# A change to a kernel

A Trainium2 kernel in raw Bass. Each change is traced through the code before it is run; then its result is given, and at the end why.

## The inputs

From the reference program:

~~~python
D_MODEL = 1024
BATCH = 1
SEQ = 512
DEPTH = 2
N_META = 16
HG_HEADS = 8
HG_KDIM = 128
HG_VDIM = 128
HG_WIDTH = HG_HEADS * HG_VDIM
HG_QK_WIDTH = HG_HEADS * HG_KDIM
CHUNK = 16
AT_HEADS = 8
AT_HEAD_DIM = 64
AT_WIDTH = AT_HEADS * 2 * AT_HEAD_DIM
MIX_WIDTH = HG_WIDTH + AT_WIDTH
Q_BLOCK = 128
ROPE_THETA = 10000.0
NORM_EPS = 1e-6
F_FLOOR = 1e-30
IN_COLS = (HG_QK_WIDTH, HG_QK_WIDTH, HG_QK_WIDTH, HG_WIDTH, HG_WIDTH,
           AT_WIDTH, AT_WIDTH, AT_WIDTH, AT_WIDTH)
IN_WIDTH = 9216
kernel_name = "hymba_hgrn2_diffattn_encoder"
_drawn_inputs = setup_inputs
def setup_inputs(seed: int = 0) -> dict:
    key = jax.random.key(seed)
    ks = jax.random.split(key, 10)
    f32 = jnp.float32
    return {
        "x": jax.random.normal(ks[0], (BATCH, SEQ, D_MODEL), f32),
        "meta_tokens": jax.random.normal(ks[1], (N_META, D_MODEL), f32),
        "norm_g": 1.0 + 0.02 * jax.random.normal(ks[2], (DEPTH, D_MODEL), f32),
        "w_in": jax.random.normal(ks[3], (DEPTH, D_MODEL, IN_WIDTH), f32) * D_MODEL ** -0.5,
        "hg_lb_logits": jax.random.normal(ks[4], (DEPTH, 2, HG_QK_WIDTH), f32),
        "hg_norm_g": 1.0 + 0.02 * jax.random.normal(ks[5], (DEPTH, HG_VDIM), f32),
        "diff_lambda": 0.1 * jax.random.normal(ks[6], (DEPTH, 4, AT_HEAD_DIM), f32),
        "diff_subln_g": 1.0 + 0.02 * jax.random.normal(ks[7], (DEPTH, 2 * AT_HEAD_DIM), f32),
        "w_out": jax.random.normal(ks[8], (DEPTH, MIX_WIDTH, D_MODEL), f32) * MIX_WIDTH ** -0.5,
        "final_norm_g": 1.0 + 0.02 * jax.random.normal(ks[9], (D_MODEL,), f32),
    }
def setup_inputs(seed=0):
    import zlib
    import numpy as np
    out = dict(_drawn_inputs(seed))
    spreads = {}
    factors = {'hg_norm_g': 4.737, 'diff_subln_g': 6.23, 'final_norm_g': 2.855}
    for name, (base, spread) in spreads.items():
        noise = np.random.default_rng([zlib.crc32(name.encode()), seed]).standard_normal(out[name].shape)
        drawn = base * np.exp(spread * noise) if base else spread * noise
        out[name] = jnp.asarray(drawn.astype(out[name].dtype))
    for name, factor in factors.items():
        out[name] = (out[name] * factor).astype(out[name].dtype)
    return out
~~~

## The kernel

This version passes the check below. Parts that the changes do not touch are left out, as marked.

~~~python
import math
from contextlib import ExitStack
import concourse.bass as bass
import numpy as np
from concourse import mybir
P = 128
DEPTH = 2
D_MODEL = 1024
N_META = 16
SEQ = 512
T = N_META + SEQ
HALF = T // 2
HG_HEADS = 8
AT_HEADS = 8
AT_HEAD_DIM = 64
HEADS = HG_HEADS + AT_HEADS
KT = D_MODEL // P
IN_TILES = 9216 // P
OUT_TILES = D_MODEL // P
NORM_EPS = 1e-6
F_FLOOR = 1e-30
ROPE_THETA = 10000.0
N_CHUNKS = SEQ // P
LEVELS = 8
META_LEVELS = 5
HG_TILES = ("zf", "zb", "q", "v", "g")
AT_TILES = ("aq", "ak", "av", "ag")
STAGE_USE = {"zf": 0, "zb": 1, "g": 2, "aq": 0, "ak": 1, "ag": 2}
TOTALS_AT = {}
_at = 0
for _m in (2, 4, 8, 16, 32, 64, 128):
    TOTALS_AT[_m] = _at
    _at += T // _m
TOTALS = _at
def layer_units():
    units = []
    for c in range(HEADS):
        units += [(what, c, i, c - 1) for i, what in enumerate(HG_TILES if c < HG_HEADS else AT_TILES)]
        if c == HG_HEADS + 1:
            units += [("outA", c, j, c - 1) for j in range(OUT_TILES)]
    return units + [("outB", HEADS, j, HEADS - 1) for j in range(OUT_TILES)]
UNITS = layer_units()
LAYER_UNITS = len(UNITS)
FIRST_UNIT = {c: next(i for i, u in enumerate(UNITS) if u[1] == c and u[0] != "outA") for c in range(HEADS)}
OUT_A_END = max(i for i, u in enumerate(UNITS) if u[0] == "outA") + 1
OUT_B = LAYER_UNITS - OUT_TILES
HG_STEPS = 2 + LEVELS + 3
AT_STEPS = 2 * 6 + 1
EARLY_K = KT - 1
EARLY_FED = EARLY_K + 4
def steps_of(c):
    return HG_STEPS if c < HG_HEADS else AT_STEPS
def fed_units(c):
    fed = [i for i, u in enumerate(UNITS) if u[3] == c]
    return fed[0], fed[-1] + 1
def pieces_by(c, s):
    if s < 0:
        return 0
    first, last = fed_units(c)
    pieces = EARLY_FED if c == HEADS - 1 else (last - first) * KT
    return (s + 1) * pieces // steps_of(c)
def units_after(c, s):
    first, _ = fed_units(c)
    if c == HEADS - 1:
        return range(0)
    return range(first + pieces_by(c, s - 2) // KT, first + pieces_by(c, s - 1) // KT)
def encoder_trunk(nc, x_t, w_units, norm_g, lb_logits, hg_gain, lambdas, at_gain, final_g,
                  level_masks, identity, rope, out_t):
    f32 = mybir.dt.float32
    f32r = mybir.dt.float32r
    i32 = mybir.dt.int32
    ALU = mybir.AluOpType
    ACT = mybir.ActivationFunctionType
    X = mybir.AxisListType.X
    N_RAW = 2
    N_CUT = 3
    ctx = ExitStack()
    with ctx:
        def sb(name, shape, dt=f32):
            return ctx.enter_context(nc.sbuf_tensor(name, shape, dt))
        def sem(name):
            return ctx.enter_context(nc.semaphore(name))
# ... lines 83 to 89 left out
        w_lo = sb("w_lo", [P, N_CUT, KT, P], f32r)
        masks = sb("masks", [P, LEVELS, P], i32)
        ident = sb("ident", [P, P])
        ones = sb("ones", [P, P])
# ... lines 94 to 131 left out
        proj = [ctx.enter_context(nc.psum_tensor(f"proj{i}", [P, 2, 512], f32)) for i in range(2)]
        pair = ctx.enter_context(nc.psum_tensor("pair", [P, 2, 512], f32))
        main = ctx.enter_context(nc.psum_tensor("main", [P, 512], f32))
        meta = ctx.enter_context(nc.psum_tensor("meta", [P, 512], f32))
# ... lines 136 to 148 left out
        level_read = sem("level_read")
        meta_read = sem("meta_read")
        v_turned = sem("v_turned")
        v_ready = sem("v_ready")
        k_turned = sem("k_turned")
        k_ready = sem("k_ready")
        kv_done = sem("kv_done")
        states_ready = sem("states_ready")
        o_done = sem("o_done")
        sq_ready = sem("sq_ready")
# ... lines 159 to 164 left out
        root_ready = sem("root_ready")
        mixed = sem("mixed")
        mix_hi_ready = sem("mix_hi_ready")
        mix_lo_ready = sem("mix_lo_ready")
# ... lines 169 to 188 left out
        def chunk(c):
            return slice(N_META + c * P, N_META + (c + 1) * P)
        def evac_count(t):
            return t // 2 + 1
        def two(ap):
            return ap.rearrange("p (h n) -> p h n", h=2)
        def block_half(x, m, half):
            first = 0 if m < N_META else N_META
            return x[:, :, first:T].rearrange("p a (b h m) -> p a b h m", h=2, m=m)[:, :, :, half, :]
        def block_totals(a, m, half):
            n = (T if m <= N_META else SEQ) // m
            skip = 1 if m == N_META else 0
            src = gate_f[:, a, 0:T] if m == 1 else \
                totals[:, a, TOTALS_AT[m] + skip:TOTALS_AT[m] + n]
            return src.rearrange("p a (b h) -> p a b h", h=2)[:, :, :, half]
        def u_out(k):
            if k < 4:
                return decay[:, k, N_META:T]
            return qkk[:, (k - 4) // 2, (k - 4) % 2, N_META:T]
        block = ctx.enter_context(nc.Block())
        @block.sync
# ... lines 210 to 228 left out
        def _(pool):
# ... lines 230 to 233 left out
            def cut_low(u):
                pool.wait_ge(hi_cut, u + 1)
                pool.tensor_tensor(w_lo[:, u % N_CUT, :, :], w_raw[:, u % N_RAW, :, :],
                                   w_hi[:, u % N_CUT, :, :].bitcast(f32), ALU.subtract)\
                    .then_inc(lo_cut, 1)
            def set_decay(l, c):
                g = l * HG_HEADS + c
                if g > 0:
                    pool.wait_ge(qk_ready, 10 * g)
                pool.memset(decay[:, 1, :], 1.0).then_inc(decay_set, 1)
                pool.memset(decay[:, 3, :], 1.0).then_inc(decay_set, 1)
            def invert_rms(n):
                pool.wait_ge(sq_ready, n + 1)
                if n > 0:
                    pool.wait_ge(o_scaled, n)
                pool.tensor_scalar(o_inv[:, :], o_sums[:, :], P * NORM_EPS, None, ALU.add)\
                    .then_inc(pool_step, 1)
                pool.wait_ge(pool_step, n + 1)
                pool.tensor_tensor(o_inv[:, :], o_inv[:, :], minus_half[:, :], ALU.pow)\
                    .then_inc(o_inv_ready, 1)
            def cut_mixed(n):
                pool.wait_ge(mix_hi_ready, n + 1)
                pool.tensor_tensor(mix_lo[:, n % 8, :], mixed_t[:, :],
                                   mix_hi[:, n % 8, :].bitcast(f32), ALU.subtract)\
                    .then_inc(mix_lo_ready, 1)
            for u in range(N_CUT):
                cut_low(u)
            for l in range(DEPTH):
                base = l * LAYER_UNITS
                def follow(units):
                    for i in units:
                        if base + i + N_CUT < DEPTH * LAYER_UNITS:
                            cut_low(base + i + N_CUT)
                follow(range(len(HG_TILES)))
                set_decay(l, 0)
                for c in range(HEADS):
                    n = l * HEADS + c
                    for s in range(steps_of(c)):
                        if s == 3 and c > 0:
                            cut_mixed(n - 1)
                        follow(units_after(c, s))
                    follow(units_after(c, steps_of(c)))
                    if c + 1 < HG_HEADS:
                        set_decay(l, c + 1)
                    invert_rms(n)
                cut_mixed(l * HEADS + HEADS - 1)
                follow(range(OUT_B, LAYER_UNITS))
        @block.scalar
        def _(act):
            own = [0]
            def step(ins):
                own[0] += 1
                ins.then_inc(act_step, 1)
                return own[0]
            def cut_high(u):
                act.wait_ge(raw_in[u % N_RAW], 16 * (u // N_RAW + 1))
                if u >= N_CUT:
                    act.wait_ge(unit_done, u - N_CUT + 1)
                act.activation(w_hi[:, u % N_CUT, :, :], w_raw[:, u % N_RAW, :, :], ACT.Copy)\
                    .then_inc(hi_cut, 1)
            def square_h(n, k):
                if n == 0:
                    act.wait_ge(x_in, 16 * (KT + 1))
                else:
                    t = (n - 1) * LAYER_UNITS + OUT_B + k
                    act.wait_ge(evacuated[t % 2], evac_count(t))
                if k >= 4:
                    act.wait_ge(h_sq_summed, n * KT + k - 4 + 1)
                act.activation(decay[:, k % 4, :], h[:, k, :], ACT.Square).then_inc(h_sq, 1)
            def root():
                act.activation(two(sq[:, :]), pair[:, :, both], ACT.Sqrt, bias=eps_count[:, :])\
                    .then_inc(root_ready, 1)
            def set_decay(l, c):
                g = l * HG_HEADS + c
                act.wait_ge(stage_read, 3 * (l * HEADS + c) + 2)
                if g > 0:
                    act.wait_ge(qk_ready, 10 * g)
                act.activation(decay[:, 0:4:2, :], gate_f[:, 0:2, :], ACT.Copy).then_inc(decay_set, 1)
            def cut_u(l):
                act.wait_ge(h_sq_summed, (l + 1) * KT)
                root()
                if l == DEPTH:
                    return
                for k in range(KT):
                    act.wait_ge(u_ready, l * KT + k + 1)
                    act.activation(u_hi[:, k, :], qk_dec[:, (k % 4) // 2, k % 2, :], ACT.Copy)\
                        .then_inc(u_hi_ready, 1)
            def evacuate(l, i):
                what, c, j, _ = UNITS[i]
                t = l * LAYER_UNITS + i
                src = proj[t % 2][:, :, both]
                if what in ("outA", "outB"):
                    act.wait_ge(unit_done, t + 1)
                else:
                    act.wait_ge(unit_done, t + 1)
                    use = (l * HEADS + c) * 3 + STAGE_USE.get(what, 0)
                    if what not in ("q", "v", "av") and use >= 2:
                        act.wait_ge(stage_read, use - 1)
                    a, b = two(stage[:, use % 2, 0, :]), two(stage[:, use % 2, 1, :])
                    done = evacuated[t % 2]
                    if what in ("zf", "zb"):
                        step(act.activation(a, src, ACT.Sigmoid))
                        act.activation(b, src, ACT.Sigmoid, scale=-1.0).then_inc(done, 1)
                    elif what == "q":
                        act.activation(two(qkk[:, c % 2, 0, :]), src, ACT.Copy).then_inc(done, 1)
                    elif what in ("v", "av"):
                        act.activation(two(v_t[:, :]), src, ACT.Copy).then_inc(done, 1)
                    elif what in ("g", "ag"):
                        if what == "g":
                            step(act.activation(a, src, ACT.Sigmoid))
                        else:
                            step(act.activation(a, src, ACT.Tanh, scale=0.5))
                        act.activation(b, src, ACT.Copy).then_inc(done, 1)
                    else:
                        act.activation(a, src, ACT.Copy,
                                       scale=AT_HEAD_DIM ** -0.5 if what == "aq" else 1.0)\
                            .then_inc(done, 1)
                if t + N_CUT < DEPTH * LAYER_UNITS:
                    cut_high(t + N_CUT)
            def copy_v(n):
                act.wait_ge(v_turned, n + 1)
                step(act.activation(v_main[:, :, :], main[:, :].rearrange("p (c n) -> p c n", c=4), ACT.Copy))
                act.activation(v_meta[:, :], meta[0:N_META, 0:P], ACT.Copy).then_inc(v_ready, 1)
            def hgrn(l, c, s):
                n, g = l * HEADS + c, l * HG_HEADS + c
                if s == 0:
                    copy_v(n)
                if s == LEVELS + 2:
                    act.wait_ge(k_turned, 2 * g + 1)
                    act.activation(cols[:, 0:4, :], pair[:, 0, :].rearrange("p (c n) -> p c n", c=4),
                                   ACT.Copy).then_inc(k_ready, 1)
                    act.wait_ge(k_turned, 2 * g + 2)
                    step(act.activation(cols[:, 4:7, :],
                                        pair[:, 1, 0:3 * P].rearrange("p (c n) -> p c n", c=3), ACT.Copy))
                    act.activation(cols[0:N_META, 7, :], meta[0:N_META, 0:P], ACT.Copy)\
                        .then_inc(k_ready, 1)
                if s == HG_STEPS - 1:
                    if n > 0:
                        act.wait_ge(o_turned, n)
                    act.wait_ge(o_done, g + 1)
                    step(act.activation(o_rows[:, 0:N_CHUNKS, :],
                                        main[:, :].rearrange("p (c n) -> p c n", c=4), ACT.Copy))
                    act.activation(o_rows[0:N_META, N_CHUNKS, :], meta[0:N_META, 0:P], ACT.Copy)\
                        .then_inc(o_taken, 1)
                    act.wait_ge(o_taken, n + 1)
                    for j in range(N_CHUNKS + 1):
                        rows = P if j < N_CHUNKS else N_META
                        ins = act.activation(o_sq[0:rows, j, :], o_rows[0:rows, j, :], ACT.Square,
                                             accum_out=o_sums[0:rows, j:j + 1])
                        if j < N_CHUNKS:
                            step(ins)
                        else:
                            ins.then_inc(sq_ready, 1)
            def attend(l, c, s):
                n, a = l * HEADS + c, l * AT_HEADS + c - HG_HEADS
                i, comp = s // 2, s % 2
                if s == 0:
                    copy_v(n)
                if i < 5:
                    rows = P if i < 4 else N_META
                    if comp == 0 and i >= 2:
                        act.wait_ge(p_ready, a * 5 + i - 1)
                    act.wait_ge(max_ready, a * 10 + 2 * i + comp + 1)
                    act.activation(two(decay[0:rows, 2 * (i % 2) + comp, :]), pair[0:rows, :, both],
                                   ACT.Exp, bias=neg_max[0:rows, i % 2, comp:comp + 1],
                                   accum_out=row_sum[0:rows, i % 2, comp:comp + 1]).then_inc(exp_done, 1)
                if comp == 0 and 2 <= i < 7:
                    j = i - 2
                    rows = P if j < 4 else N_META
                    if j == 0:
                        act.wait_ge(o_turned, n)
                    act.wait_ge(pv_done, a * 5 + j + 1)
                    inv = row_inv[0:rows, j % 2, 0:1]
                    act.activation(o_rows[0:rows, j, :], meta[0:rows, 0:P], ACT.Copy, scale=inv)\
                        .then_inc(pv_read if j < 4 else o_taken, 1)
                    if j < 4:
                        act.wait_ge(pv_read, a * 4 + j + 1)
                    else:
                        act.wait_ge(o_taken, n + 1)
                    act.activation(o_sq[0:rows, j, :], o_rows[0:rows, j, :], ACT.Square,
                                   accum_out=o_sums[0:rows, j:j + 1]).then_inc(act_step if j < 4 else sq_ready, 1)
                    if j < 4:
                        own[0] += 1
                if comp == 1 and 1 <= i < 6:
                    j = i - 1
                    rows = P if j < 4 else N_META
                    act.wait_ge(p_turned, a * 5 + j + 1)
                    step(act.activation(cols[:, 0:4, 0:rows],
                                        main[:, :].rearrange("p (c n) -> p c n", c=4)[:, :, 0:rows],
                                        ACT.Copy))
                    act.activation(cols[0:N_META, 4, 0:rows], meta[0:N_META, 0:rows], ACT.Copy)\
                        .then_inc(pt_ready, 1)
            def round_mixed(l, c):
                n = l * HEADS + c
                if c >= HG_HEADS:
                    act.wait_ge(unit_done, l * LAYER_UNITS + OUT_A_END)
                act.wait_ge(mixed, n + 1)
                act.activation(mix_hi[:, c % 8, :], mixed_t[:, :], ACT.Copy).then_inc(mix_hi_ready, 1)
            act.wait_ge(ones_set, 4)
            for u in range(N_RAW):
                cut_high(u)
            for k in range(KT):
                square_h(0, k)
            for u in range(N_RAW, N_CUT):
                cut_high(u)
            for l in range(DEPTH):
                cut_u(l)
                if l == 0:
                    act.wait_ge(lb_max, 1)
                    act.activation(lb_work[:, 0:2, :], lb_work[:, 0:2, :], ACT.Exp).then_inc(lb_exp, 1)
                    act.wait_ge(lb_max, 2)
                    act.activation(lam_sum[:, :, :], lam_sum[:, :, :], ACT.Exp).then_inc(lb_exp, 1)
                for i in range(len(HG_TILES)):
                    evacuate(l, i)
                set_decay(l, 0)
                for c in range(HEADS):
                    for s in range(steps_of(c)):
                        (hgrn if c < HG_HEADS else attend)(l, c, s)
                        if s == 3 and c > 0:
                            round_mixed(l, c - 1)
                        for i in units_after(c, s):
                            evacuate(l, i)
                    for i in units_after(c, steps_of(c)):
                        evacuate(l, i)
                    if c + 1 < HG_HEADS:
                        set_decay(l, c + 1)
                round_mixed(l, HEADS - 1)
                for i in range(OUT_B, LAYER_UNITS):
                    evacuate(l, i)
                    square_h(l + 1, i - OUT_B)
            cut_u(DEPTH)
        @block.vector
        def _(dve):
            own = [0]
            def step(ins):
                own[0] += 1
                ins.then_inc(dve_step, 1)
                return own[0]
            def after(w):
                dve.wait_ge(dve_step, w)
            def prepare_lower_bounds():
# ... lines 475 to 511 left out
            def inverse_rms(roots):
                dve.wait_ge(root_ready, roots)
                return step(dve.reciprocal(sq[:, :], sq[:, :]))
            def norm_u(l):
                after(inverse_rms(l + 1))
# ... lines 517 to 529 left out
            def norm_out():
                after(inverse_rms(DEPTH + 1))
                for k in range(KT):
                    dve.scalar_tensor_tensor(u_out(k), h[:, k, N_META:T], g_final[:, k:k + 1],
                                             sq[:, N_META:T], ALU.mult, ALU.mult).then_inc(out_ready, 1)
            def follow(l, i):
                what, c, j, _ = UNITS[i]
                t = l * LAYER_UNITS + i
                n = l * HEADS + c
                if what in ("outA", "outB"):
                    dve.wait_ge(unit_done, t + 1)
                    dve.tensor_tensor(two(h[:, j, :]), two(h[:, j, :]), proj[t % 2][:, :, both], ALU.add)\
                        .then_inc(evacuated[t % 2], 1)
                    return
                if what in ("q", "v", "av"):
                    return
                use = n * 3 + STAGE_USE[what]
                dve.wait_ge(evacuated[t % 2], evac_count(t))
                if use:
                    dve.wait_ge(stage_read, use)
                a, b = stage[:, use % 2, 0, :], stage[:, use % 2, 1, :]
                if what in ("zf", "zb"):
                    d = 0 if what == "zf" else 1
                    row = d * HG_HEADS + c
                    oml = one_minus_lb[:, l, row:row + 1]
                    w = step(dve.tensor_scalar(a, a, oml, lb[:, l, row:row + 1], ALU.mult, ALU.add))
                    step(dve.tensor_scalar(qkk[:, c % 2, 1 + d, :], b, oml, None, ALU.mult))
                    after(w)
                    if d == 0:
                        step(dve.tensor_scalar(gate_f[:, 2, :], a, F_FLOOR, None, ALU.max))
                    dve.tensor_scalar(gate_f[:, d, :], a, F_FLOOR, None, ALU.max)\
                        .then_inc(stage_read, 1)
                elif what == "g":
                    dve.tensor_tensor(gates[:, c % 2, :], a, b, ALU.mult).then_inc(stage_read, 1)
                elif what == "ag":
                    dve.scalar_tensor_tensor(gates[:, c % 2, :], a, 1.0, b, ALU.add, ALU.mult)\
                        .then_inc(stage_read, 1)
                else:
                    d = 0 if what == "aq" else 1
                    w1 = step(dve.stream_shuffle(b, a, [r ^ 1 for r in range(32)]))
                    step(dve.tensor_tensor(gate_f[:, 0, :], a, cos_sin[:, 0, :], ALU.mult))
                    after(w1)
                    w = step(dve.tensor_tensor(gate_f[:, 1, :], b, cos_sin[:, 1, :], ALU.mult))
                    after(w)
                    dve.tensor_tensor(qkk[:, c % 2, d, :], gate_f[:, 0, :], gate_f[:, 1, :], ALU.add)\
                        .then_inc(stage_read, 1)
            def copy_level(g, lv):
                dve.wait_ge(level_done, g * LEVELS + lv + 1)
                src = pair[:, lv % 2, :].rearrange("p (c n) -> p c n", c=N_CHUNKS)
                if lv == 0:
                    dve.tensor_copy(score[:, :, :], src).then_inc(level_read, 1)
                else:
                    dve.wait_ge(level_read, g * LEVELS + lv)
                    mask = masks[:, lv, :].unsqueeze(1).to_broadcast([P, N_CHUNKS, P])
                    dve.copy_predicated(score[:, :, :], mask, src).then_inc(level_read, 1)
            def copy_meta_levels(g):
                dve.wait_ge(level_done, g * LEVELS + META_LEVELS)
                w = step(dve.tensor_copy(score_meta[:, :], meta[0:N_META, 0:N_META]))
                for lv in range(1, META_LEVELS):
                    after(w)
                    ins = dve.copy_predicated(score_meta[:, :], masks[0:N_META, lv, 0:N_META],
                                              meta[0:N_META, lv * N_META:(lv + 1) * N_META])
                    if lv < META_LEVELS - 1:
                        w = step(ins)
                    else:
                        ins.then_inc(meta_read, 1)
            last_decay = {}
            def level_products(g, c, lv):
                m = 2 ** (lv - 1)
                qkk_c, dst = qkk[:, c % 2, :, :], qk_dec[:, lv % 2, :, :]
                if lv == 1:
                    dve.wait_ge(decay_set, 3 * (g + 1))
                if lv >= 2:
                    dve.wait_ge(level_done, g * LEVELS + lv - 1)
                    after(last_decay["second"])
                step(dve.tensor_tensor(block_half(dst, m, 1), block_half(qkk_c[:, 0:3:2, :], m, 1),
                                       block_half(decay[:, 0:2, :], m, 1), ALU.mult))
                if lv >= 2:
                    after(last_decay["first"])
                dve.tensor_tensor(block_half(dst, m, 0), block_half(qkk_c[:, 0:2, :], m, 0),
                                  block_half(decay[:, 2:4, :], m, 0), ALU.mult).then_inc(qk_ready, 1)
                if lv >= 2:
                    after(last_decay["totals"])
                first = 0 if m < N_META else N_META
                n_pairs = (T - first) // (2 * m)
                out_at = TOTALS_AT[2 * m]
                last_decay["totals"] = step(dve.tensor_tensor(
                    totals[:, :, out_at:out_at + n_pairs],
                    block_totals(slice(0, 3), m, 0), block_totals(slice(0, 3), m, 1), ALU.mult))
                def spread(a, half):
                    t = block_totals(a, m, half)
                    return t.unsqueeze(3).to_broadcast([P, 2, n_pairs, m])
                second = block_half(decay[:, 0:2, :], m, 1)
                last_decay["second"] = step(dve.tensor_tensor(second, second, spread(slice(0, 2), 0), ALU.mult))
                firsts = block_half(decay[:, 2:4, :], m, 0)
                last_decay["first"] = step(dve.tensor_tensor(firsts, firsts, spread(slice(1, 3), 1), ALU.mult))
            def chain_states(g):
# ... lines 627 to 631 left out
                for j in range(3):
# ... lines 633 to 643 left out
                    else:
                        ins.then_inc(states_ready, 1)
            def scale_output(n):
                dve.wait_ge(o_inv_ready, n + 1)
                rows = o_rows[:, 0:N_CHUNKS, :]
                step(dve.tensor_tensor(rows, rows, o_inv[:, 0:N_CHUNKS].unsqueeze(2)
                                       .to_broadcast([P, N_CHUNKS, P]), ALU.mult))
                rows = o_rows[0:N_META, N_CHUNKS, :]
                dve.tensor_scalar(rows, rows, o_inv[0:N_META, N_CHUNKS:N_CHUNKS + 1], None, ALU.mult)\
                    .then_inc(o_scaled, 1)
            def gate_output(l, c):
                n = l * HEADS + c
                gain = g_hg[:, l:l + 1] if c < HG_HEADS else g_at[:, l:l + 1]
                dve.wait_ge(o_turned, n + 1)
                dve.wait_ge(stage_read, 3 * n + 3)
                if n > 0:
                    dve.wait_ge(mix_lo_ready, n)
                step(dve.scalar_tensor_tensor(mixed_t[:, 0:N_META], meta[:, 0:N_META], gain,
                                              gates[:, c % 2, 0:N_META], ALU.mult, ALU.mult))
                dve.scalar_tensor_tensor(mixed_t[:, N_META:T], main[:, :], gain,
                                         gates[:, c % 2, N_META:T], ALU.mult, ALU.mult).then_inc(mixed, 1)
            def hgrn(l, c, s):
                n, g = l * HEADS + c, l * HG_HEADS + c
                if s == 0:
                    dve.wait_ge(stage_read, 3 * n + 2)
                    if c > 0:
                        dve.wait_ge(o_done, g)
                    dve.tensor_tensor(qk_dec[:, 0, 1, :], qkk[:, c % 2, 1, :], qkk[:, c % 2, 2, :],
                                      ALU.add).then_inc(qk_ready, 1)
                elif s == 1:
                    level_products(g, c, 1)
                    if c > 0:
                        scale_output(n - 1)
                elif s == 2:
                    if c > 0:
                        gate_output(l, c - 1)
                elif s <= LEVELS:
                    level_products(g, c, s - 1)
                    copy_level(g, s - 3)
                    if s - 3 == META_LEVELS - 1:
                        copy_meta_levels(g)
                elif s == LEVELS + 1:
                    dve.wait_ge(level_done, g * LEVELS + 7)
                    after(last_decay["first"])
                    dve.tensor_tensor(qk_dec[:, 0, :, :], qkk[:, c % 2, 0:3:2, :], decay[:, 0:2, :],
                                      ALU.mult).then_inc(qk_ready, 1)
                    copy_level(g, LEVELS - 2)
                elif s == LEVELS + 2:
                    copy_level(g, LEVELS - 1)
                    dve.tensor_tensor(qk_dec[:, 1, :, :], qkk[:, c % 2, 0:2, :], decay[:, 2:4, :],
                                      ALU.mult).then_inc(qk_ready, 1)
                elif s == LEVELS + 3:
                    chain_states(g)
            def row_max(a, i, comp):
                rows = P if i < 4 else N_META
                dve.wait_ge(s_done, a * 10 + 2 * i + comp + 1)
                dve.tensor_reduce(neg_max[0:rows, i % 2, comp:comp + 1], pair[0:rows, :, both],
                                  axis=mybir.AxisListType.XY, op=ALU.max, negate=True)\
                    .then_inc(max_ready, 1)
            def attend(l, c, s):
                a = l * AT_HEADS + c - HG_HEADS
                i, comp = s // 2, s % 2
                if s == 1:
                    scale_output(l * HEADS + c - 1)
                elif s == 2:
                    gate_output(l, c - 1)
                if i < 5:
                    row_max(a, i, comp)
                if comp == 0 and 1 <= i < 6:
                    j = i - 1
                    r = slice(0, P if j < 4 else N_META)
                    dve.wait_ge(exp_done, a * 10 + 2 * j + 2)
                    w = step(dve.reciprocal(row_inv[r, j % 2, :], row_sum[r, j % 2, :]))
                    after(w)
                    w = step(dve.scalar_tensor_tensor(row_inv[r, j % 2, 1:2], row_inv[r, j % 2, 1:2],
                                                      lam[r, l:l + 1], row_sum[r, j % 2, 0:1],
                                                      ALU.mult, ALU.mult))
                    if j >= 2:
                        dve.wait_ge(p_turned, a * 5 + j - 1)
                    after(w)
                    e0, e1 = decay[r, 2 * (j % 2), :], decay[r, 2 * (j % 2) + 1, :]
                    dve.scalar_tensor_tensor(qk_dec[r, j % 2, 0, :], e1, row_inv[r, j % 2, 1:2], e0,
                                             ALU.mult, ALU.add).then_inc(p_ready, 1)
            prepare = True
            for l in range(DEPTH):
                if prepare:
                    dve.wait_ge(x_in, 16 * (KT + 1))
                    w = step(dve.tensor_scalar(g_in[:, :, :], g_in[:, :, :], math.sqrt(D_MODEL), None,
                                               ALU.mult))
                    after(w)
# ... lines 734 to 746 left out
                scale_output(l * HEADS + HEADS - 1)
                gate_output(l, HEADS - 1)
                for i in range(OUT_B, LAYER_UNITS):
                    follow(l, i)
            norm_out()
        @block.tensor
        def _(pe):
            def piece(l, i, k):
# ... lines 755 to 768 left out
                for w, x, p in ((wh, hi, 0), (wh, lo, 1), (wl, hi, 2)):
                    for n, cols_n in enumerate(halves):
                        ins = pe.matmul(proj[t % 2][:, n, both], w, x[:, k, cols_n],
                                        start=(k == 0 and p == 0), stop=(k == KT - 1 and p == 2))
                if k == KT - 1:
                    ins.then_inc(unit_done, 1)
            def feed(l, c, s):
                first, _ = fed_units(c)
                in_unit = EARLY_K if c == HEADS - 1 else KT
                for q in range(pieces_by(c, s - 1), pieces_by(c, s)):
                    piece(l, first + q // in_unit, q % in_unit)
            def sum_squares(n, k):
                if n == 0 and k == 0:
                    pe.wait_ge(ones_set, 4)
                pe.wait_ge(h_sq, n * KT + k + 1)
                for b, cols_n in enumerate(halves):
                    ins = pe.matmul(pair[:, b, both], ones[:, :], decay[:, k % 4, cols_n],
                                    start=(k == 0), stop=(k == KT - 1))
                ins.then_inc(h_sq_summed, 1)
            def turn_v(l, c):
                if l == 0 and c == 0:
                    pe.wait_ge(consts_in, 16 * 8)
                t = l * LAYER_UNITS + FIRST_UNIT[c] + (3 if c < HG_HEADS else 2)
                pe.wait_ge(evacuated[t % 2], evac_count(t))
                if l * HEADS + c > 0:
                    pe.wait_ge(o_taken, l * HEADS + c)
                for j in range(N_CHUNKS):
                    pe.transpose(main[:, j * P:(j + 1) * P], v_t[:, chunk(j)], ident[:, :])
                pe.transpose(meta[0:N_META, 0:P], v_t[:, 0:N_META], ident[:, :]).then_inc(v_turned, 1)
            def level(g, c, lv):
                pe.wait_ge(qk_ready, g * 10 + lv + 1)
                if lv >= 2:
                    pe.wait_ge(level_read, g * LEVELS + lv - 1)
                q = qkk[:, c % 2, 0, :] if lv == 0 else qk_dec[:, lv % 2, 0, :]
                k = qk_dec[:, lv % 2, 1, :]
                if lv < META_LEVELS:
                    pe.matmul(meta[0:N_META, lv * N_META:(lv + 1) * N_META], k[:, 0:N_META],
                              q[:, 0:N_META], start=True, stop=True)
                for j in range(N_CHUNKS):
                    ins = pe.matmul(pair[:, lv % 2, j * P:(j + 1) * P], k[:, chunk(j)], q[:, chunk(j)],
                                    start=True, stop=True)
                ins.then_inc(level_done, 1)
            def turn_output(n):
                pe.wait_ge(o_scaled, n + 1)
                for j in range(N_CHUNKS):
                    pe.transpose(main[:, j * P:(j + 1) * P], o_rows[:, j, :], ident[:, :])
                pe.transpose(meta[:, 0:N_META], o_rows[0:N_META, N_CHUNKS, :], ident[0:N_META, 0:N_META])\
                    .then_inc(o_turned, 1)
            def hgrn(l, c, s):
                n, g = l * HEADS + c, l * HG_HEADS + c
                if s == 0:
                    turn_v(l, c)
                elif s == 1:
                    pe.wait_ge(v_ready, n + 1)
                    if c > 0:
                        turn_output(n - 1)
                elif s < LEVELS + 2:
                    if s == 2 and c > 0:
                        pe.wait_ge(mixed, n)
                        pe.wait_ge(states_ready, g)
                    level(g, c, s - 2)
                elif s == LEVELS + 2:
                    pe.wait_ge(qk_ready, g * 10 + 9)
                    pe.wait_ge(level_read, g * LEVELS + 7)
                    for j in range(N_CHUNKS):
                        ins = pe.transpose(pair[:, 0, j * P:(j + 1) * P], qk_dec[:, 0, 1, chunk(j)],
                                           ident[:, :])
                    ins.then_inc(k_turned, 1)
                    pe.wait_ge(qk_ready, g * 10 + 10)
                    pe.wait_ge(level_read, g * LEVELS + 8)
                    pe.wait_ge(meta_read, g + 1)
                    for j in range(N_CHUNKS - 1):
                        pe.transpose(pair[:, 1, j * P:(j + 1) * P], qk_dec[:, 1, 1, chunk(j)], ident[:, :])
                    pe.transpose(meta[0:N_META, 0:P], qk_dec[:, 1, 1, 0:N_META], ident[:, :])\
                        .then_inc(k_turned, 1)
                elif s == LEVELS + 3:
                    pe.wait_ge(k_ready, 2 * g + 1)
                    for j in range(N_CHUNKS):
                        ins = pe.matmul(pair[:, 0, j * P:(j + 1) * P], cols[:, j, :], v_main[:, j, :],
                                        start=True, stop=True)
                    ins.then_inc(kv_done, 1)
                    pe.wait_ge(k_ready, 2 * g + 2)
                    pe.matmul(pair[:, 1, 0:P], cols[0:N_META, 7, :], v_meta[:, :], start=True, stop=True)
                    for j in range(N_CHUNKS - 1):
                        ins = pe.matmul(pair[:, 1, (j + 1) * P:(j + 2) * P], cols[:, 4 + j, :],
                                        v_main[:, j, :], start=True, stop=True)
                    ins.then_inc(kv_done, 1)
                else:
                    pe.wait_ge(states_ready, g + 1)
                    for j in range(N_CHUNKS):
                        out = main[:, j * P:(j + 1) * P]
                        pe.matmul(out, score[:, j, :], v_main[:, j, :], start=True, stop=False)
                        pe.matmul(out, qk_dec[:, 0, 0, chunk(j)], state_f[:, j, :], start=False,
                                  stop=(j == 3))
                        if j < 3:
                            pe.matmul(out, qk_dec[:, 1, 0, chunk(j)], state_b[:, j + 1, :],
                                      start=False, stop=True)
                    out = meta[0:N_META, 0:P]
                    pe.matmul(out, score_meta[:, :], v_meta[:, :], start=True, stop=False)
                    pe.matmul(out, qk_dec[:, 1, 0, 0:N_META], state_b[:, 0, :], start=False, stop=True)\
                        .then_inc(o_done, 1)
            def attend(l, c, s):
                n, a = l * HEADS + c, l * AT_HEADS + c - HG_HEADS
                i, comp = s // 2, s % 2
                if s == 0:
                    turn_v(l, c)
                    pe.wait_ge(stage_read, 3 * n + 2)
                    if c == HG_HEADS:
                        pe.wait_ge(states_ready, (l + 1) * HG_HEADS)
                if s == 1:
                    pe.wait_ge(v_ready, n + 1)
                    turn_output(n - 1)
                if i < 5:
                    rows = P if i < 4 else N_META
                    cs = chunk(i) if i < 4 else slice(0, N_META)
                    part = slice(comp * AT_HEAD_DIM, (comp + 1) * AT_HEAD_DIM)
                    if s > 0:
                        pe.wait_ge(exp_done, a * 10 + s)
                    for b, keys in enumerate(halves):
                        ins = pe.matmul(pair[0:rows, b, both], qkk[part, c % 2, 0, cs],
                                        qkk[part, c % 2, 1, keys], start=True, stop=True)
                    ins.then_inc(s_done, 1)
                if comp == 0 and 2 <= i < 7:
                    j = i - 2
                    rows = P if j < 4 else N_META
                    pe.wait_ge(pt_ready, a * 5 + j + 1)
                    for kk in range(4):
                        pe.matmul(meta[0:rows, 0:P], cols[:, kk, 0:rows], v_main[:, kk, :],
                                  start=(kk == 0), stop=False)
                    pe.matmul(meta[0:rows, 0:P], cols[0:N_META, 4, 0:rows], v_meta[:, :],
                              start=False, stop=True).then_inc(pv_done, 1)
                if comp == 1 and 1 <= i < 6:
                    j = i - 1
                    rows = P if j < 4 else N_META
                    if j == 0:
                        pe.wait_ge(mixed, n)
                    else:
                        pe.wait_ge(pv_read, a * 4 + j)
                    pe.wait_ge(p_ready, a * 5 + j + 1)
                    p = qk_dec[0:rows, j % 2, 0, :]
                    for kk in range(4):
                        pe.transpose(main[:, kk * P:kk * P + rows], p[:, chunk(kk)], ident[0:rows, 0:rows])
                    pe.transpose(meta[0:N_META, 0:rows], p[:, 0:N_META], ident[0:rows, 0:rows])\
                        .then_inc(p_turned, 1)
            for k in range(KT):
                sum_squares(0, k)
            for l in range(DEPTH):
# ... lines 916 to 924 left out
                pe.wait_ge(o_taken, (l + 1) * HEADS)
                turn_output(l * HEADS + HEADS - 1)
                for j in range(OUT_TILES):
                    for k in range(EARLY_K if j < 2 else 0, KT):
# ... lines 929 to 932 left out
def packed_weights(w_in, w_out):
# ... lines 934 to 936 left out
    for l in range(DEPTH):
        for i, (what, c, j, _) in enumerate(UNITS):
# ... lines 939 to 946 left out
            units[l * LAYER_UNITS + i] = tile.reshape(KT, P, P).transpose(1, 0, 2)
    return units
def constants():
    s, t = np.meshgrid(np.arange(P), np.arange(P), indexing="ij")
    level = np.zeros((P, P), np.int64)
    for lv in range(1, LEVELS):
        level[(s ^ t) >= 2 ** (lv - 1)] = lv
    masks = np.stack([(level == lv) for lv in range(LEVELS)], axis=1).astype(np.int32)
    inv = np.float32(ROPE_THETA) ** (-np.arange(0, AT_HEAD_DIM, 2, dtype=np.float32) / np.float32(AT_HEAD_DIM))
    ang = np.arange(T, dtype=np.float32)[None, :] * inv.astype(np.float32)[:, None]
# ... lines 957 to 960 left out
    rope[:, 1] = np.sin(ang)[pair] * np.where(row % 2 == 0, -1.0, 1.0)[:, None]
    return masks, np.eye(P, dtype=np.float32), rope
def kernel(x, meta_tokens, norm_g, w_in, hg_lb_logits, hg_norm_g, diff_lambda, diff_subln_g,
           w_out, final_norm_g):
# ... lines 965 to 987 left out
    args = [nc.dram_tensor(k, v.shape, mybir.dt.from_np(v.dtype), kind="ExternalInput").ap()
            for k, v in arrays.items()]
    out = nc.dram_tensor("out_t", (KT, P, SEQ), mybir.dt.float32, kind="ExternalOutput").ap()
    encoder_trunk(nc, *args, out)
    r = run_bass_kernel_spmd(nc, [arrays], core_ids=[0])
    return r.results[0]["out_t"].reshape(D_MODEL, SEQ).T.reshape(1, SEQ, D_MODEL)
~~~

## The check

Each version is built for the chip and then run in the instruction-level simulator with its race detector on. The run must end, and the outputs must be finite and agree with the reference within bounds. A version can fail by a data race, a semaphore race, a deadlock, NaN or inf, wrong values, a read of memory that it has not written, or a refusal by the build. The simulator fills memory that was never written with NaN and refuses most reads of bytes that still belong to an earlier tile.

## Change 1, to the kernel above

~~~diff
--- before.py
+++ after.py
@@ -46,10 +46,13 @@
 OUT_B = LAYER_UNITS - OUT_TILES
 HG_STEPS = 2 + LEVELS + 3
 AT_STEPS = 2 * 6 + 1
+TURN_STEP = META_LEVELS + 3
 EARLY_K = KT - 1
 EARLY_FED = EARLY_K + 4
 def steps_of(c):
     return HG_STEPS if c < HG_HEADS else AT_STEPS
+def mix_step(c):
+    return TURN_STEP + 1 if c < HG_HEADS else 3
 def fed_units(c):
     fed = [i for i, u in enumerate(UNITS) if u[3] == c]
     return fed[0], fed[-1] + 1
@@ -269,7 +272,7 @@
                 for c in range(HEADS):
                     n = l * HEADS + c
                     for s in range(steps_of(c)):
-                        if s == 3 and c > 0:
+                        if s == mix_step(c) and c > 0:
                             cut_mixed(n - 1)
                         follow(units_after(c, s))
                     follow(units_after(c, steps_of(c)))
@@ -356,7 +359,7 @@
                 act.activation(v_meta[:, :], meta[0:N_META, 0:P], ACT.Copy).then_inc(v_ready, 1)
             def hgrn(l, c, s):
                 n, g = l * HEADS + c, l * HG_HEADS + c
-                if s == 0:
+                if s == 1:
                     copy_v(n)
                 if s == LEVELS + 2:
                     act.wait_ge(k_turned, 2 * g + 1)
@@ -387,8 +390,6 @@
             def attend(l, c, s):
                 n, a = l * HEADS + c, l * AT_HEADS + c - HG_HEADS
                 i, comp = s // 2, s % 2
-                if s == 0:
-                    copy_v(n)
                 if i < 5:
                     rows = P if i < 4 else N_META
                     if comp == 0 and i >= 2:
@@ -397,6 +398,8 @@
                     act.activation(two(decay[0:rows, 2 * (i % 2) + comp, :]), pair[0:rows, :, both],
                                    ACT.Exp, bias=neg_max[0:rows, i % 2, comp:comp + 1],
                                    accum_out=row_sum[0:rows, i % 2, comp:comp + 1]).then_inc(exp_done, 1)
+                if s == 1:
+                    copy_v(n)
                 if comp == 0 and 2 <= i < 7:
                     j = i - 2
                     rows = P if j < 4 else N_META
@@ -449,7 +452,7 @@
                 for c in range(HEADS):
                     for s in range(steps_of(c)):
                         (hgrn if c < HG_HEADS else attend)(l, c, s)
-                        if s == 3 and c > 0:
+                        if s == mix_step(c) and c > 0:
                             round_mixed(l, c - 1)
                         for i in units_after(c, s):
                             evacuate(l, i)
@@ -672,16 +675,16 @@
                                       ALU.add).then_inc(qk_ready, 1)
                 elif s == 1:
                     level_products(g, c, 1)
+                elif s == 2:
                     if c > 0:
                         scale_output(n - 1)
-                elif s == 2:
-                    if c > 0:
-                        gate_output(l, c - 1)
                 elif s <= LEVELS:
                     level_products(g, c, s - 1)
                     copy_level(g, s - 3)
                     if s - 3 == META_LEVELS - 1:
                         copy_meta_levels(g)
+                    if s == TURN_STEP and c > 0:
+                        gate_output(l, c - 1)
                 elif s == LEVELS + 1:
                     dve.wait_ge(level_done, g * LEVELS + 7)
                     after(last_decay["first"])
@@ -703,12 +706,12 @@
             def attend(l, c, s):
                 a = l * AT_HEADS + c - HG_HEADS
                 i, comp = s // 2, s % 2
+                if i < 5:
+                    row_max(a, i, comp)
                 if s == 1:
                     scale_output(l * HEADS + c - 1)
                 elif s == 2:
                     gate_output(l, c - 1)
-                if i < 5:
-                    row_max(a, i, comp)
                 if comp == 0 and 1 <= i < 6:
                     j = i - 1
                     r = slice(0, P if j < 4 else N_META)
@@ -816,17 +819,17 @@
                     .then_inc(o_turned, 1)
             def hgrn(l, c, s):
                 n, g = l * HEADS + c, l * HG_HEADS + c
-                if s == 0:
+                if s == 1:
                     turn_v(l, c)
-                elif s == 1:
-                    pe.wait_ge(v_ready, n + 1)
-                    if c > 0:
+                elif 2 <= s < LEVELS + 2:
+                    if s == 2:
+                        pe.wait_ge(v_ready, n + 1)
+                        if c > 0:
+                            pe.wait_ge(states_ready, g)
+                    level(g, c, s - 2)
+                    if s == TURN_STEP and c > 0:
+                        pe.wait_ge(meta_read, g + 1)
                         turn_output(n - 1)
-                elif s < LEVELS + 2:
-                    if s == 2 and c > 0:
-                        pe.wait_ge(mixed, n)
-                        pe.wait_ge(states_ready, g)
-                    level(g, c, s - 2)
                 elif s == LEVELS + 2:
                     pe.wait_ge(qk_ready, g * 10 + 9)
                     pe.wait_ge(level_read, g * LEVELS + 7)
@@ -837,6 +840,8 @@
                     pe.wait_ge(qk_ready, g * 10 + 10)
                     pe.wait_ge(level_read, g * LEVELS + 8)
                     pe.wait_ge(meta_read, g + 1)
+                    if c > 0:
+                        pe.wait_ge(mixed, n)
                     for j in range(N_CHUNKS - 1):
                         pe.transpose(pair[:, 1, j * P:(j + 1) * P], qk_dec[:, 1, 1, chunk(j)], ident[:, :])
                     pe.transpose(meta[0:N_META, 0:P], qk_dec[:, 1, 1, 0:N_META], ident[:, :])\
@@ -871,13 +876,9 @@
                 n, a = l * HEADS + c, l * AT_HEADS + c - HG_HEADS
                 i, comp = s // 2, s % 2
                 if s == 0:
-                    turn_v(l, c)
                     pe.wait_ge(stage_read, 3 * n + 2)
                     if c == HG_HEADS:
                         pe.wait_ge(states_ready, (l + 1) * HG_HEADS)
-                if s == 1:
-                    pe.wait_ge(v_ready, n + 1)
-                    turn_output(n - 1)
                 if i < 5:
                     rows = P if i < 4 else N_META
                     cs = chunk(i) if i < 4 else slice(0, N_META)
@@ -888,6 +889,11 @@
                         ins = pe.matmul(pair[0:rows, b, both], qkk[part, c % 2, 0, cs],
                                         qkk[part, c % 2, 1, keys], start=True, stop=True)
                     ins.then_inc(s_done, 1)
+                if s == 1:
+                    turn_v(l, c)
+                if s == 2:
+                    pe.wait_ge(v_ready, n + 1)
+                    turn_output(n - 1)
                 if comp == 0 and 2 <= i < 7:
                     j = i - 2
                     rows = P if j < 4 else N_META
~~~

### Trace

1. The hunks in order.
 - Constants: `TURN_STEP = META_LEVELS + 3` is 8, and `mix_step(c)` is 9 for HGRN heads and 3 for attention heads.
 - Pool: `cut_mixed(n - 1)` moves to s == 9 in HGRN heads (mixed_t, mix_lo, mix_hi_ready, mix_lo_ready).
 - ScalarE hgrn: `copy_v(n)` moves from s == 0 to s == 1 (main, meta, v_main, v_meta, v_turned, v_ready).
 - ScalarE attend: `copy_v(n)` moves to s == 1, after the Exp.
 - ScalarE loop: `round_mixed` moves to mix_step.
 - VectorE hgrn: `scale_output` moves to s == 2 and `gate_output` to s == 8 (o_rows, o_inv, main, meta, mixed_t, gates).
 - VectorE attend: `row_max` goes ahead of `scale_output` and `gate_output`.
 - TensorE hgrn: `turn_v` moves from s == 0 to s == 1. The v_ready wait moves to s == 2, where the states_ready wait already stood. `turn_output` moves to s == 8 behind a meta_read wait. The first condition of the if chain changes from `s == 0` to `s == 1`, and `elif s < LEVELS + 2` becomes `elif 2 <= s < LEVELS + 2`.
 - TensorE hgrn, s == 10: `wait_ge(mixed, n)` is added before the pair bank 1 and meta transposes.
 - TensorE attend: `turn_v` moves to s == 1 and the v_ready wait with `turn_output` to s == 2, both after the score matmuls.

2. New names. `mix_step` reads TURN_STEP and HG_HEADS at call time, both at module level. META_LEVELS is defined above TURN_STEP. No new tile or operand kind appears, so space and operand legality are unchanged.

3. Late gate_output in an HGRN head, taking g = 1 (n = 1, c = 1). VectorE at s == 8 runs `level_products(g, c, 7)`, `copy_level(g, 5)`, then `gate_output(l, 0)`, which waits for o_turned ≥ 1. TensorE at s == 8 issues `level(g, c, 6)`. That level needs qk_ready ≥ 10 + 7, and the increment for level 6 comes at VectorE s == 7. It also needs level_read ≥ 8 + 5, from copy_level(g, 4), again at VectorE s == 7. The meta_read wait of 2 is met by `copy_meta_levels`, called when s - 3 == 4, so s == 7 too. Then turn_output runs after o_scaled ≥ 1 from VectorE s == 2. These waits form no cycle.

4. Do the meta and main banks stay ordered there? Levels 0 to 4 write meta columns 0:80 at TensorE s == 2..6, and VectorE has read them by meta_read. turn_output writes meta[:, 0:16] and main after that wait. ScalarE's copy_v reads of both were covered by `pe.wait_ge(v_ready, n + 1)` at s == 2. The later meta transpose at s == 10 stands behind `pe.wait_ge(mixed, n)`, and the main write at s == 12 comes later in the same queue. Ordered.

5. Could the gates slot be overwritten early? gate_output(l, c-1) at s == 8 reads gates[:, (c-1) % 2], the slot that head c+1 will use. For c = 1, the fed "g" unit is index 4 of five. Units_after reaches it only when pieces_by(c, s-1) is 40. For s = 12, pieces_by(1, 11) is 12 * 40 // 13 = 36, giving 4 units, so "g" is followed at s == 13. That is after s == 8 on the same VectorE stream, and behind its wait on `evacuated` for that unit, which ScalarE raises after its wait on `mixed` in round_mixed.

6. Mixing handoff: ScalarE round_mixed at s == 9 waits for mixed ≥ n, produced at VectorE s == 8. Pool cut_mixed at s == 9 waits for mix_hi_ready. The next gate_output waits for `mix_lo_ready` ≥ n. These counts line up.

7. The TensorE if chain in hgrn needs every s value, because a first branch was renumbered. s runs over range(13), 0 to 12, with LEVELS + 2 = 10 and LEVELS + 3 = 11. After the change:
 - s == 1 meets `if s == 1`.
 - s == 2..9 meet `elif 2 <= s < LEVELS + 2`.
 - s == 10 and s == 11 meet their own branches, whose conditions the diff leaves as they are.
 - s == 12 takes `else:`.
 - What takes s == 0? The old `if s == 0` is gone, and the lower bound 2 excludes it from the second branch. It falls to `else:`, the branch for the last step.

8. What that `else:` does first: `pe.wait_ge(states_ready, g + 1)`. At l = 0, c = 0 this waits for states_ready ≥ 1. The TensorE driver loop is partly left out, but the old body held turn_v at s == 0 and the final output at s == 12, so both step numbers were issued. No printed diff line changes that loop.

9. Who raises states_ready? The increment is `ins.then_inc(states_ready, 1)` in chain_states, called by VectorE at `elif s == LEVELS + 3`, s == 11. Its body is partly left out, but its call site is printed. VectorE in head 0 runs as follows.
 - s == 0 waits for stage_read ≥ 2, with the first units' projections already fed; qk_ready becomes 1.
 - s == 1 runs level_products(0, 0, 1); qk_ready becomes 2.
 - s == 2 does nothing for c == 0.
 - s == 3 runs level_products(0, 0, 2), whose first wait is `dve.wait_ge(level_done, g * LEVELS + lv - 1)`, level_done ≥ 1.

10. level_done is raised only in `level`, called on TensorE at s == 2. TensorE is held at s == 0 on states_ready ≥ 1. So TensorE waits for VectorE s == 11, and VectorE stands at s == 3 waiting for TensorE s == 2. Could another engine break it? ScalarE at s == 1 waits in copy_v for v_turned ≥ 1, which TensorE's `turn_v` would give at s == 1, behind the same held wait. Pool reaches at most `follow` or `invert_rms(0)`, which waits for sq_ready from ScalarE s == 12. No engine other than VectorE increments states_ready. The wait is never met.

11. Does anything fail before that point? The held matmuls never issue, so `score`, `state_f` and `state_b` are not read unwritten. `main` and `meta` are untouched so far. ScalarE's earlier sum-of-squares work, cut_u and the first five evacuations are unchanged by the diff, as are VectorE's s == 0 and s == 1 writes to qk_dec. Nothing new runs concurrently before the stall.

12. The attention hunks, for completeness. At s == 1 TensorE issues scores after exp_done, then turn_v. VectorE does row_max, then scale_output. ScalarE does Exp, then copy_v. At s == 2 TensorE waits for v_ready, then turn_output waits for o_scaled from VectorE s == 1, and VectorE gates after row_max. The first transposes of p into main at s == 3 keep `pe.wait_ge(mixed, n)`. This side closes without a cycle. TensorE attend uses independent `if` statements, so moving s == 0 work there exposes no fallthrough.

13. Weighing: the rescheduling of turn_v, turn_output and gate_output appears consistent in counts and banks. The TensorE hgrn chain, however, sends s == 0 into the final-output branch, and the very first head then waits on states_ready ≥ 1, which depends on work queued behind that wait. It holds on every schedule and comes before any other candidate. The forecast is a deadlock in the first HGRN head of layer 0.

Verdict before the run: it deadlocks (chance of passing: 2 in 100).

### Result

The version deadlocked.

~~~text
DeadlockException: Deadlock detected!
simulate(): machine quiescent with 54 timeline(s) still parked — deadlock:
  core 0 I-1147: parked on SemWait { wait: SyncWait { sync_type: semaphore, id: 117, ant_name: Some("v_turned"), wait_mode: sem_ge_imm, wait_value: Some(1), wait_reg: None }, receive_overhead_ns: 8 }
  core 0 I-3672: parked on SemWait { wait: SyncWait { sync_type: semaphore, id: 114, ant_name: Some("level_done"), wait_mode: sem_ge_imm, wait_value: Some(1), wait_reg: None }, receive_overhead_ns: 11 }
  core 0 I-461: parked on SemWait { wait: SyncWait { sync_type: semaphore, id: 106, ant_name: Some("hi_cut"), wait_mode: sem_ge_imm, wait_value: Some(9), wait_reg: None }, receive_overhead_ns: 35 }
[cut]
~~~

## Trying a fix

Steps 7 to 10 found it: step 0 of TensorE's `hgrn` lands in `else:`. The shown parks fit: `copy_v` on `v_turned` 1, `level_products` on `level_done` 1, `cut_low(8)` on `hi_cut` 9; TensorE's line is cut. Naming the last step in that branch leaves step 0 empty.

~~~diff
--- before.py
+++ after.py
@@ -859,5 +859,5 @@
                                         v_main[:, j, :], start=True, stop=True)
                     ins.then_inc(kv_done, 1)
-                else:
+                elif s == HG_STEPS - 1:
                     pe.wait_ge(states_ready, g + 1)
                     for j in range(N_CHUNKS):
~~~

`HG_STEPS - 1` is 12, so the output matmuls issue once per head and step 0 passes to `turn_v`. Each `o_done` count is then raised once. The moved `turn_output` and `gate_output` stand behind `meta_read` and `o_turned`, and step 10 waits for `mixed`. The remaining risk is a wait in the left-out driver or `piece` lines that leaned on the old `turn_v` at step 0; likely they wait for themselves, so a pass is favoured. Chance of passing: 90 in 100.

The patched version passed the check.

The run confirms that naming the last step cures the deadlock; it adds no wait and keeps all of the rescheduling, whose order passes in the simulator; the patched version was not run on a chip. The moved waits were tested together, not one by one. The try's remark that the left-out driver and `piece` lines wait for themselves was a guess; the pass is consistent with it but does not show those lines.

## Why change 1 failed

The deciding rule is the code's own if chain: a bare `else:` takes every step that no earlier branch names, and here it opens with a wait whose increment depends on work queued behind it on the same engine. Before the change, `if s == 0:` caught that step. A chip would hang too, since the waits cannot be met on any schedule, a cause that the Trainium skill's page on debugging hangs lists.

The trace in hindsight. The forecast of a deadlock was right. Step 7 decided it, by running s from 0 to 12 through the chain; steps 8 to 10 followed the wait to the cycle. Step 10 left Pool at "`follow` or `invert_rms(0)`"; the message places it in `follow`. Steps 8 and 9 rested partly on the left-out TensorE driver loop and the body of `chain_states`. The pass of the patched version supports steps 3 to 6 and 12: the moved `turn_v`, `turn_output` and `gate_output` hold in the simulator once the branch is fixed.

To carry over. When a branch of an if chain over step numbers is renumbered, removed or narrowed, run every step value through the chain and see which ones now reach a bare `else:` and what it does and waits for.
